# A change to a kernel

A Trainium2 kernel in Tile. Each change is traced through the code before it is run; then its result is given, and at the end why.

## The inputs

From the reference program:

~~~python
D_MODEL = 1024
BATCH = 1
SEQ = 512
DEPTH = 2
N_MIXERS = 4
DN_ALPHA = (2.0 * DEPTH) ** 0.25
DN_BETA = (8.0 * DEPTH) ** -0.25
LN_EPS = 1e-5
GDN_HEADS = 8
GDN_DK = D_MODEL // GDN_HEADS
GDN_DV = D_MODEL // GDN_HEADS
GDN_CONV = 4
GDN_CHUNK = 64
RET_HEADS = 4
RET_DK = D_MODEL // RET_HEADS
RET_DV = 2 * D_MODEL // RET_HEADS
RET_CHUNK = 128
RET_ROPE_BASE = 10000.0
GMLP_CHUNK = 128
GMLP_WIDTH = 2 * D_MODEL
GMLP_GROUPS = 8
SB_HEADS = 16
SB_DH = D_MODEL // SB_HEADS
SB_BLOCK = 128
FFN_HIDDEN = ((8 * D_MODEL // 3 + 255) // 256) * 256
FFN_CONV = 3
F32 = jnp.float32
DEPTH_2 = 1
HG_HEADS = 4
HG_HD = 128
HG_WIDTH = HG_HEADS * HG_HD
HG_CHUNK = 64
NSA_HEADS = 8
NSA_KV_HEADS = 2
NSA_HD = 64
NSA_GROUP = NSA_HEADS // NSA_KV_HEADS
NSA_WIDTH = NSA_HEADS * NSA_HD
NSA_KV_WIDTH = NSA_KV_HEADS * NSA_HD
N_BRANCH = 3
CMP_BLOCK = 32
CMP_STRIDE = 16
CMP_HIDDEN = 256
SLC_BLOCK = 64
SLC_TOPK = 16
SLC_Q_CHUNK = 64
WIN = 512
WIN_Q_BLOCK = 128
ROPE_DIM = NSA_HD // 4
def setup_inputs(seed=0):
    out = dict(first_inputs(seed))
    for name, value in second_inputs(seed + 1).items():
        if name != "x":
            out[name + "_2"] = value
    return out
def setup_inputs(seed=0):
    import zlib
    import numpy as np
    out = dict(_drawn_inputs(seed))
    spreads = {}
    factors = {'cond_b': 8.0,
     'ada_b': 4.429,
     'ffn_conv_b': 8.0,
     'gdn_norm_w': 8.0,
     'norm1_g_2': 6.833,
     'hg_norm_g_2': 22.073,
     'q_norm_g_2': 93.804,
     'k_norm_g_2': 30.593,
     'pe_cmp_2': 200.0,
     'norm2_g_2': 20.198,
     'conv_b_2': 20.775}
    for name, (base, spread) in spreads.items():
        noise = np.random.default_rng([zlib.crc32(name.encode()), seed]).standard_normal(out[name].shape)
        drawn = base * np.exp(spread * noise) if base else spread * noise
        out[name] = __import__('jax').numpy.asarray(drawn.astype(out[name].dtype))
    for name, factor in factors.items():
        out[name] = (out[name] * factor).astype(out[name].dtype)
    return out
~~~

## The kernel

This version passes the check below. Parts that the changes do not touch are left out, as marked.

~~~python
import math
from contextlib import ExitStack
from itertools import chain
import numpy as np
import concourse.bass as bass
import concourse.tile as tile
from concourse import mybir
from concourse._compat import with_exitstack
import concourse._compat as _compat
def _warn_once_fixed(msg, *args, **kwargs):
    kwargs.pop("level", None)
_compat.warn_once_per_call_stack = _warn_once_fixed
# ... lines 13 to 22 left out
OP = mybir.AluOpType
AX = mybir.AxisListType
PSUM = bass.MemoryType.PSUM
P = 128
T = 512
D = 1024
# ... lines 29 to 52 left out
def shape_constants():
# ... lines 54 to 95 left out
    put("gam", g.reshape(P, 4 * T))
# ... lines 97 to 104 left out
def kernel_body(ctx: ExitStack, tc: tile.TileContext, a, out: bass.AP):
# ... lines 106 to 108 left out
    class Engine:
        def __init__(self, eng):
            self.eng, self.last = eng, None
        def __getattr__(self, name):
            f = getattr(self.eng, name)
            def call(*args, **kw):
                r = f(*args, **kw)
                if strict[0] and self.last is not None:
                    nosync(r, self.last)
                self.last = r
                return r
            return call
    V, A, G, PE = [Engine(e) for e in (nc.vector, nc.scalar, nc.gpsimd, nc.tensor)]
    def nosync(later, earlier):
        tc.add_manual_dep(later.ins, earlier.ins.name,
                          mybir.DependencyInfo(mybir.DependencyClass.NoSync, mybir.DependencyReason.DATA), reason="order")
    cpool = ctx.enter_context(tc.tile_pool(name="cpool", bufs=1))
    wpool = ctx.enter_context(tc.tile_pool(name="wpool", bufs=1))
# ... lines 127 to 133 stand in the diff
        name = SETS.get(func)
        if name is None:
            return A.activation(o, i, func, **kw)
        if table[0] != name:
            load = A.preload_act_table_set(name)
            for u in table[2]:
                nosync(load, u)
            table[:3] = [name, load, []]
        r = A.activation(o, i, func, **kw)
        nosync(r, table[1])
        table[2].append(r)
        return r
    UK = 2
    NA, NZ, NB, NT, NQ, NS = 48, 8, 3, 6, 10, 12
    def at(dt=F32, name="at"):
        return apool.tile([P, T], dt, name=name, tag="a", bufs=NA)
    def zt(dt=F32, name="zt"):
        return apool.tile([P, T], dt, name=name, tag="z", bufs=NZ)
    def bt(dt=F32, name="bt"):
        return apool.tile([P, 2, T], dt, name=name, tag="b", bufs=NB)
    def tt(name="tt"):
        return tpool.tile([P, T], F32, name=name, tag="t", bufs=NT)
    def qt(name="qt", dt=F32):
        return tpool.tile([P, P], dt, name=name, tag="q", bufs=NQ)
    def sm(name="sm", n=64):
        return tpool.tile([P, 64], F32, name=name, tag="s", bufs=NS)[:, :n]
    def mmp(name="mm"):
        return psum.tile([P, T], F32, name=name, tag="mm", bufs=4)
    def psp(name="ps"):
        return psum.tile([P, T], F32, name=name, tag="ps", bufs=4)
# ... lines 164 to 189 left out
    ones = cpool.tile([P, P], F32, name="ones")
# ... lines 191 to 202 left out
    for half, src in ((0, vec), (1, vecb)):
# ... lines 204 to 207 left out
    def col(name, k=0, n=1):
        o = VOFF[name] + k
        return vecT[:, o:o + n]
# ... lines 211 to 215 left out
    def wunit(src, k0, nk, c0):
        raw = ahead.pop((k0, c0)) if (k0, c0) in ahead else wload(src, k0, nk, c0)
        tick()
        return split_unit(raw, nk, 256)
    def split_unit(raw, nk, n):
        hi = wpool.tile([P, UK, 256], F32R, name="wh", tag="wh", bufs=3)[:, :nk, :n]
        lo = wpool.tile([P, UK, 256], F32R, name="wl", tag="wl", bufs=3)[:, :nk, :n]
# ... lines 223 to 226 left out
        PE.matmul(ps, w[0], h[0], start=first, stop=False)
        PE.matmul(ps, w[0], h[1], start=False, stop=False)
        pace[1] = PE.matmul(ps, w[1], h[0], start=False, stop=last)
# ... lines 230 to 236 left out
        for _ in dense_gen(*args, **kw):
            pass
    later = []
    def dense_gen(hs, src, groups, evac, feed=None, split_last=False, late_low=False, mid=None):
        if callable(hs):
            hs = hs()
        kt = len(hs) if feed is None else 8
        def products(k, cells):
# ... lines 245 to 251 left out
            for ps, hi, lo in cells:
                PE.matmul(ps, hi, h[0], start=k == 0, stop=False)
                PE.matmul(ps, lo, h[0], start=False, stop=False)
            for ps, hi, lo in cells:
                pace[1] = PE.matmul(ps, hi, h[1], start=False, stop=k == kt - 1)
        for gn, grp in enumerate(groups):
            pss = []
            for g in grp:
                pss.append([(mmp if len(pss) < 2 else psp)() for _ in range(2)])
            held = []
            for k0 in range(0, kt, UK):
                nk = min(UK, kt - k0)
                if len(hs) <= k0:
                    feed(k0)
                us = [wunit(src, k0, nk, g[0]) for g in grp]
                if split_last and gn == len(groups) - 1 and k0 >= kt - 2 * UK:
                    held += [(k0 + k, us[0][0][:, k], us[0][1][:, k]) for k in range(nk)]
                    continue
                for k in range(nk):
                    products(k0 + k, [(pss[gi][n], hi[:, k, n * P:n * P + P], lo[:, k, n * P:n * P + P])
                                      for gi, (hi, lo) in enumerate(us) for n in range(2)])
# ... lines 273 to 277 left out
            if held:
                for n in range(2):
                    for k, hi, lo in held:
                        products(k, [(pss[0][n], hi[:, n * P:n * P + P], lo[:, n * P:n * P + P])])
                    while later:
                        later.pop(0)[1]()
                    for f in evac(grp[0][1] * 2 + n, pss[0][n]) or []:
                        f()
                yield
# ... lines 287 to 313 stand in the diff
        f = tt("hf")
        V.tensor_scalar(f, src, ca, cb, op0=OP.mult, op1=OP.add)
        act(hi, src, AF.Identity, bias=cb, scale=ca)
        table[3] = V.tensor_sub(lo, f, hi)
        return hi, lo
    def feed_split(hs, k0, src, ca, cb):
        if k0:
            for j in (k0, k0 + 1):
                hs.append(affine_split(src(j), ca(j), cb(j)))
            return
        his, los, fs = [at(F32R, "hh") for _ in range(2)], [at(F32R, "hl") for _ in range(2)], [tt("hf") for _ in range(2)]
        was, strict[0] = strict[0], True
        x0 = src(0)
        table[4] = V.tensor_scalar(his[0], x0, ca(0), cb(0), op0=OP.mult, op1=OP.add)
        act(fs[0], x0, AF.Identity, bias=cb(0), scale=ca(0))
        x1 = src(1)
        act(his[1], x1, AF.Identity, bias=cb(1), scale=ca(1))
        V.tensor_sub(los[0], fs[0], his[0])
        V.tensor_scalar(fs[1], x1, ca(1), cb(1), op0=OP.mult, op1=OP.add)
        table[3] = V.tensor_sub(los[1], fs[1], his[1])
        strict[0] = was
        hs += list(zip(his, los))
    def rsqrt_newton(dst, y0, v, eps, tmp):
        V.scalar_tensor_tensor(tmp, y0, -0.5, y0, op0=OP.mult, op1=OP.mult)
        V.scalar_tensor_tensor(tmp, v, eps, tmp, op0=OP.add, op1=OP.mult)
        V.scalar_tensor_tensor(dst, tmp, 1.5, y0, op0=OP.add, op1=OP.mult)
    X = cpool.tile([P, 8, T], F32, name="X")
    ecol = cpool.tile([P, 8], F32, name="ecol")
    e2col = cpool.tile([P, 8], F32, name="e2col")
    act(e2col, col("c_2", 0, 8), AF.Silu)
    mod = [cpool.tile([P, 48], F32, name=f"mod{l}") for l in range(3)]
    def rows_to_cols(ps, nblk, dst, bias, nq=4):
# ... lines 346 to 424 left out
    jobs, late, adps, cnt, pace = [], [], {}, [0], [1, None]
    def paced(ins):
        if pace[1] is not None:
            tc.add_manual_dep(ins.ins, pace[1].ins.name,
                              mybir.DependencyInfo(mybir.DependencyClass.NoSync, mybir.DependencyReason.DATA),
                              reason="pace")
# ... lines 431 to 436 left out
    def ada_step():
# ... lines 438 to 442 left out
        if len(late) > 1 or (late and not jobs):
            (w, e, m, bname, n, k0, acc), aw = late.pop(0)
            if k0 == 0:
                acc.append(wpool.tile([P, T], F32, name="adacc", tag="adacc", bufs=2))
                paced(V.tensor_scalar(acc[0], aw[:, 0], e[:, 0:1], None, op0=OP.mult))
            else:
                V.scalar_tensor_tensor(acc[0], aw[:, 0], e[:, k0:k0 + 1], acc[0], op0=OP.mult, op1=OP.add)
            V.scalar_tensor_tensor(acc[0], aw[:, 1], e[:, k0 + 1:k0 + 2], acc[0], op0=OP.mult, op1=OP.add)
            if k0 == 6:
                q, v = n % 2, n // 2
                if q == 0:
                    adps[0] = psp("pad")
                ps = adps[0]
                PE.matmul(ps[64 * q:64 * q + 64], ones[:, :64], acc[0], start=True, stop=True,
                          tile_position=(0, 64 * q))
                if q == 1:
                    rows_to_cols(ps, 4, m[:, v * 8:(v + 1) * 8], col(bname, v * 8, 8), 2)
    def tick():
        cnt[0] += 1
        if cnt[0] % pace[0] == 0:
            ada_step()
    def ada_finish():
        while jobs or late:
            ada_step()
    def out_x():
        for i in range(4):
            for hf in range(2):
                po = psp("po")
                for k in range(4):
                    PE.transpose(po[:, k * P:(k + 1) * P], X[:, hf * 4 + k, i * P:(i + 1) * P], ident)
                ob = tt("ob")
                if hf:
                    V.tensor_copy(ob, po)
                else:
                    act(ob, po, AF.Copy)
# ... lines 478 to 484 stand in the diff
            sq = s2 if j == 0 else tt("sq")
            act(sq, X[:, j], AF.Square)
            return sq
        def shift():
            pm = psp("pm")
            PE.matmul(pm, ones, s1, start=True, stop=True)
            act(m0, pm, AF.Copy, scale=1.0 / 512)
            for i in range(8):
                V.tensor_sub(X[:, i], X[:, i], m0)
        def squares():
# ... lines 495 to 500 stand in the diff
            p1, p2 = st["p"] = psp("p1"), psp("p2")
            PE.matmul(p1, ones, s1, start=True, stop=False)
            PE.matmul(p2, ones, s2, start=True, stop=False)
        def evac(j, ps):
            V.scalar_tensor_tensor(X[:, j], ps, gcol[:, j:j + 1], X[:, j], op0=OP.mult, op1=OP.add)
            if j == 1:
                G.tensor_tensor(s1, X[:, 0], X[:, 1], op=OP.add)
            elif j in (2, 3, 4, 5):
                G.tensor_tensor(s1, s1, X[:, j], op=OP.add)
# ... lines 510 to 523 stand in the diff
        act(d2, p1, AF.Square, scale=1.0 / D)
        act(dl, p1, AF.Copy, scale=1.0 / D)
        var = tt("var")
        V.scalar_tensor_tensor(var, p2, 1.0 / D, d2, op0=OP.mult, op1=OP.subtract)
        y0 = tt("y0")
        act(y0, var, AF.Ln, bias=eps_l)
        act(y0, y0, AF.Exp, scale=-0.5)
        for j in range(8):
            if j < 2:
                V.tensor_sub(X[:, j], X[:, j], dl)
# ... lines 534 to 539 stand in the diff
        V.tensor_scalar(g1, mod[l][:, s * 8:s * 8 + 8], 1.0 / ALPHA, 1.0 / ALPHA, op0=OP.mult, op1=OP.add)
        return g1
# ... lines 542 to 566 stand in the diff
            if k0 == 6:
                affine()
        return hs, feed
    def conv(ps, dst, taps, bias=None):
        K = len(taps)
        if bias is None:
            act(dst, ps, AF.Identity, scale=taps[K - 1])
        else:
            act(dst, ps, AF.Identity, scale=taps[K - 1], bias=bias)
# ... lines 576 to 582 stand in the diff
            j = tag % 64
            def g0():
                gate[j] = tt("fgate")
                conv(ps, gate[j], [col("ffn_conv_w", l * 66 + t_ * 22 + j) for t_ in range(3)],
                     col("ffn_conv_b", l * 22 + j))
            def u1():
                if 8 <= j < 14:
                    if j % 2 == 0:
                        hidb[0] = bt(F32R, "ulb")
                    hl = hidb[0][:, j % 2]
                else:
                    hl = (zt if j >= 14 else at)(F32R, "ul")
                hid[j] = split(gate[j], (at, lambda *_: hl), ("uh", "ul"))
            if tag < 64:
                return [g0, lambda: act(gate[j], gate[j], AF.Silu)]
            return [lambda: V.tensor_mul(gate[j], gate[j], ps), u1]
        groups = [[(0, 0), (FF, 32)]]
        for g in range(1, 11):
# ... lines 601 to 607 stand in the diff
        ssq = cpool.tile([P, 64], F32, name="ssq")
        def taps(j):
            return [col("gdn_conv_w", t_ * 24 + j) for t_ in range(4)]
        def transposed(src):
            pt = psp("ptr")
            for c in range(4):
                PE.transpose(pt[:, c * P:(c + 1) * P], src[:, c * P:(c + 1) * P], ident)
            return pt
        def ev(tag, ps):
# ... lines 617 to 631 left out
            def s2():
# ... lines 633 to 643 left out
        dense_fm(hs, w, [[(1024, 0), (1280, 1), (1536, 2)], [(1792, 3)]], ev, feed, mid=mid)
        pab = mmp("pab")
        for k0 in range(0, 8, 4):
# ... lines 647 to 650 left out
            hi, lo = split_unit(abw.rearrange("p k n -> p (k n)").rearrange("p (a b) -> p a b", a=2), 2, 256)
            hi, lo = [x.rearrange("p a b -> p (a b)").rearrange("p (k n) -> p k n", k=4) for x in (hi, lo)]
# ... lines 653 to 660 left out
        u, e1, sp = tt("abu"), tt("abe"), tt("abs")
# ... lines 662 to 672 left out
        cc = cpool.tile([P, 10, 32], F32, name="gdncols")
# ... lines 674 to 688 left out
        def l2norm(o):
# ... lines 690 to 692 left out
            y0, tm = sm("y0", 32), sm("tm", 32)
# ... lines 694 to 705 left out
        for i, v in enumerate((row1, gc)):
            hi = rc[:, 32 * i:32 * i + 32]
# ... lines 708 to 716 left out
        def decayed(h, lhs, rhs, roff, dst):
            pk = psp("pk")
            pr = psp("pr")
# ... lines 720 to 723 left out
            PE.matmul(pr.rearrange("p (c t) -> p c t", c=4), dsel[:, u:u + 1].to_broadcast([P, P]), rt, start=False, stop=True)
            for c in range(4):
                cs = slice(c * P, c * P + P)
                PE.matmul(pk[:, cs], lhs[:, cs], rhs[:, cs], start=True, stop=True)
            for c in range(4):
                j = h * 4 + c
                cs = slice(c * P, c * P + P)
                act(arg[:, cs], pr[:, cs], AF.Exp, bias=ngc[:, j:j + 1])
                V.scalar_tensor_tensor(dst[:, cs], pk[:, cs], rk[:, j:j + 1], arg[:, cs], op0=OP.mult, op1=OP.mult)
        U = {}
        diag = bt(name="diag").rearrange("p a (b c) -> p (a b) c", c=32)
        for h in range(8):
# ... lines 736 to 738 left out
            for b in range(4):
                bs = slice(32 * b, 32 * b + 32)
                if b % 2:
                    V.tensor_copy(diag[bs, 4 * h:4 * h + 4, :], u3[bs, :, bs])
                else:
                    act(diag[bs, 4 * h:4 * h + 4, :], u3[bs, :, bs], AF.Copy)
                G.memset(u3[bs, :, bs], 0.0)
        blk = bt(name="blk").rearrange("p a (b c) -> p (a b) c", c=32)
        V.transpose(blk, diag.rearrange("p h t -> p t h"))
        dv = bt(name="dinv").rearrange("p a (b c) -> p (a b) c", c=32)
        tmp = bt(name="dtmp").rearrange("p a (b c) -> p (a b) c", c=32)
        V.memset(dv, 0.0)
        V.memset(dv.rearrange("p a b -> p (a b)")[:, 0:1024:33], 1.0)
        for s in range(31):
            n, m = 31 - s, s + 1
            x_ = tmp.rearrange("p a b -> p (a b)")[:, :n * m].rearrange("p (a b) -> p a b", b=m)
            G.tensor_tensor(x_, blk[:, s + 1:, s].unsqueeze(2).to_broadcast([P, n, m]),
# ... lines 756 to 766 stand in the diff
        VT = {}
        def four(f, lhs, rhs):
            pq = psp("pq")
            for c in range(4):
                cs = slice(c * P, c * P + P)
                PE.matmul(pq[:, cs], lhs[:, cs], rhs[:, cs], start=True, stop=True)
            return f(pq)
        def acopy(pq):
            o = tt("tb")
            act(o, pq, AF.Copy)
# ... lines 777 to 781 left out
        for h in range(8):
            db = dbd[h % 2]
            for b in range(4):
                bs = slice(32 * b, 32 * b + 32)
                V.tensor_copy(db[bs, :, bs], dcm[bs, 4 * h:4 * h + 4, :])
# ... lines 787 to 795 left out
        ada_jobs(a["ada_w"][0], ecol, mod[0], "ada_b0", range(2, 5))
# ... lines 797 to 803 left out
        S = [Sg[:, h * P:(h + 1) * P] for h in range(8)]
# ... lines 805 to 842 left out
        def step(c, h):
            cs, j, h0 = slice(c * P, c * P + P), h * 4 + c, h // 4 * 4
            d = {}
            def s0():
# ... lines 847 to 858 left out
                p1, p2 = mmp("sc1"), psp("sc2")
# ... lines 860 to 876 left out
            def s2():
# ... lines 878 to 910 left out
    def retention(hs, feed):
# ... lines 912 to 920 left out
        def ev_qk(j, ps):
# ... lines 922 to 924 left out
            p1, p2 = held.pop(j - 1), held.pop(j)
            d1, d2 = at(name="rq1"), at(name="rq2")
            m2, m4 = tt("m2"), tt("m4")
            V.tensor_mul(d1, p1, rot[:, 0])
            V.tensor_mul(m2, p2, rot[:, 1])
            G.tensor_tensor(d1, d1, m2, op=OP.subtract)
            V.tensor_mul(d2, p1, rot[:, 1])
            V.tensor_mul(m4, p2, rot[:, 0])
            G.tensor_tensor(d2, d2, m4, op=OP.add)
# ... lines 934 to 937 left out
        dense_fm(hs, w, [order[:2]] + [[o] for o in order[2:]], ev_qk, feed, late_low=True)
        AT = {}
        for h in range(4):
            tiles = [at(name="AT") for _ in range(2)]
            half = at(name="AT2") if h % 2 == 0 else half
            place = {0: tiles[0], 1: tiles[1][:, :384], 3: tiles[1][:, 384:], 2: half[:, (h % 2) * 256:(h % 2) * 256 + 256]}
            for j in range(4):
                n = T - j * P
                ps = psp("rsc")
# ... lines 947 to 951 left out
        vv = {}
        def ev_v(cc):
            def f(i, ps):
                h, hf = cc // 2, cc % 2
                if hf == 0:
                    vv[i, h] = at(name="rv")
# ... lines 958 to 964 stand in the diff
            gate[j] = zt(name="rg") if j < 8 else at(name="rg") if j < 14 else spare[:, j - 14]
            act(gate[j], ps, AF.Silu)
        dense_fm(hs, w, [[(4096 + g * 256, g)] for g in range(8)], ev_g)
        res = []
        for h in range(4):
            o = []
            st, mv, rsd, tm = sm("bst", 24), sm("bmv", 8), sm("brs", 4), sm("btm", 4)
            for i in range(4):
                po = psp("rpo")
# ... lines 974 to 978 left out
                act(oi, po, AF.Copy)
                o.append(oi)
            act(rsd, mv[:, 1:8:2], AF.Ln, bias=eps_r)
            act(rsd, rsd, AF.Exp, scale=-0.5)
            rsqrt_newton(rsd, rsd, mv[:, 1:8:2], eps_r, tm)
            for i in range(4):
                V.tensor_scalar(o[i], o[i], mv[:, 2 * i:2 * i + 1], rsd[:, i:i + 1], op0=OP.subtract, op1=OP.mult)
            for d in range(4):
                pt = psp("rpt")
                for i in range(4):
                    PE.transpose(pt[:, i * P:(i + 1) * P], o[i][:, d * P:(d + 1) * P], ident)
                g = gate[4 * h + d]
# ... lines 991 to 1005 stand in the diff
        act(y0, y0, AF.Exp, scale=-0.5)
        rsqrt_newton(y0, y0, var, eps_r, tm)
        hs = []
        def row(j):
            t_ = tt("xr")
            r = V.tensor_mul(t_, X[:, j], y0)
            if j > 1:
                nosync(r, table[4])
            return t_
# ... lines 1015 to 1020 stand in the diff
            V.scalar_tensor_tensor(X[:, j], ps, mod[2][:, gi * 8 + j:gi * 8 + j + 1], X[:, j],
                                   op0=OP.mult, op1=OP.add)
            if squares is None:
                return
            sq = s2 if j == 0 else tt("sq")
            act(sq, X[:, j], AF.Square)
            if 0 < j < 6:
                V.tensor_add(s2, s2, sq)
            if j == 5:
                squares.append(psp("prms"))
                later.append([1, lambda: PE.matmul(squares[0], ones, s2, start=True, stop=False)])
            if j > 5:
                PE.matmul(squares[0], ones, sq, start=False, stop=j == 7)
        return dense_gen(hs, src, [[(g * 256, g)] for g in range(4)], evac, split_last=squares is not None)
    def residual2(*args):
        for _ in residual_gen(*args):
            pass
    def ffn2(hs, feed):
        gate, hid, hidb = {}, {}, {}
        def taps(j):
            return [col("conv_w_2", t_ * 44 + j) for t_ in range(3)], col("conv_b_2", j)
        def ev(tag, ps):
# ... lines 1043 to 1047 left out
            def u2():
                if 8 <= j < 14:
                    if j % 2 == 0:
                        hidb[0] = bt(F32R, "ulb")
                    hl = hidb[0][:, j % 2]
                else:
                    hl = (zt if j >= 14 else at)(F32R, "ul")
# ... lines 1055 to 1075 left out
        V.tensor_scalar(rn, rn, magic, None, op0=OP.subtract)
# ... lines 1077 to 1082 left out
        V.tensor_scalar(rn, rc, math.pi, None, op0=OP.is_gt)
# ... lines 1084 to 1093 left out
        V.tensor_scalar(gq, gq, 0.125, None, op0=OP.mult)
# ... lines 1095 to 1097 left out
        paced(V.tensor_tensor(ltm, l0, l1, op=OP.max))
# ... lines 1099 to 1108 left out
    def mixer2(hs, feed):
# ... lines 1110 to 1114 left out
        def ev_h(tag, ps):
            kind, h = tag // 8, tag % 8
            if kind == 0:
# ... lines 1118 to 1127 left out
                def s2():
# ... lines 1129 to 1144 left out
        def ev_kv(br):
            def f(i, ps):
                if br == 0:
                    K[i] = at(name="nK")
                    VV[i] = zt(name="nV")[:, :260].rearrange("p (b g d) -> p b g d", b=2, g=2)
                    V.memset(VV[i][:, :, :, 64:65], 1.0)
                act(K[i][:, br * P:(br + 1) * P], ps[:, :P], AF.Copy)
                if br == 0:
                    act(K[i][:, 384:], ps[:, P:], AF.Copy)
                else:
                    act(VV[i][:, br - 1, :, 0:64], ps[:, P:].rearrange("p (g d) -> p g d", g=2), AF.Copy)
                if br == 2:
                    sq = tt("nsq")
                    G.tensor_tensor(sq[:, :384], K[i][:, :384], K[i][:, :384], op=OP.mult)
                    V.tensor_reduce(ssk[:, i * 6:i * 6 + 6], sq[:, :384].rearrange("p (n d) -> p n d", d=64),
                                    axis=AX.X, op=OP.add)
            return f
        def ev_q(hf):
            def f(i, ps):
                if hf == 0:
                    Q[i] = at(name="nQ")
                act(Q[i][:, hf * 256:(hf + 1) * 256], ps, AF.Copy)
                if hf == 1:
                    sq = tt("nsq")
                    G.tensor_tensor(sq, Q[i], Q[i], op=OP.mult)
                    V.tensor_reduce(ssq_[:, i * 8:i * 8 + 8], sq.rearrange("p (n d) -> p n d", d=64),
                                    axis=AX.X, op=OP.add)
            return f
        def nsa_norm(ss, r_):
            n = ss.shape[1]
            V.tensor_scalar(ss, ss, 1.0 / 64, None, op0=OP.mult)
            act(r_, ss, AF.Ln, bias=eps_r)
            act(r_, r_, AF.Exp, scale=-0.5)
            rsqrt_newton(r_, r_, ss, eps_r, sm("ntm", n))
        def rope(x3, n, i):
            cb = rc[:, i, :].unsqueeze(1).to_broadcast([P, n, 8])
            sb = rs[:, i, :].unsqueeze(1).to_broadcast([P, n, 8])
            ts = [sm("rp%d" % u)[:, :n * 8].rearrange("p (n d) -> p n d", d=8) for u in range(4)]
            V.tensor_tensor(ts[0], x3[:, :, 0:8], cb, op=OP.mult)
            V.tensor_tensor(ts[1], x3[:, :, 8:16], sb, op=OP.mult)
            V.tensor_tensor(ts[2], x3[:, :, 8:16], cb, op=OP.mult)
# ... lines 1186 to 1195 stand in the diff
                "p a b -> p (a b)").rearrange("p (k n) -> p k n", k=4)
            V.memset(gw, 0.0)
            SP.dma_start(gw[:, :, :24], rows(w[k0 * P:(k0 + 4) * P, 3328:3352]))
            hi, lo = split_unit(gw.rearrange("p k n -> p (k n)").rearrange("p (a b) -> p a b", a=2), 2, 256)
            hi, lo = [x.rearrange("p a b -> p (a b)").rearrange("p (k n) -> p k n", k=4) for x in (hi, lo)]
            for k in range(4):
                mm3(pg, (hi[:, k], lo[:, k]), hs[k0 + k], k0 + k == 0, k0 + k == 7)
        gz, ge = tt("ngz"), tt("nge")
        act(gz[:32], pg[:32], AF.Copy)
        dense_fm(hs, w, [[(512, 0), (768, 1)]], ev_h)
        V.scalar_tensor_tensor(ge[:32], gz[:32], -1.0, gz[:32], op0=OP.mult, op1=OP.min)
        act(ge[:32], ge[:32], AF.Exp)
        act(ge[:32], ge[:32], AF.Ln, bias=1.0)
        V.scalar_tensor_tensor(ge[:32], gz[:32], 0.0, ge[:32], op0=OP.min, op1=OP.subtract)
        act(ge[:32], ge[:32], AF.Exp)
        pgt = psp("pgt")
        for i in range(4):
            PE.transpose(pgt[:, i * 32:i * 32 + 32], ge[:32, i * P:(i + 1) * P], ident[:32, :32])
        gates = qt("gates").rearrange("p (i n) -> p i n", i=4)
# ... lines 1215 to 1217 left out
        bsel = qt("bsel").rearrange("p (b d) -> p b d", b=2)
        V.memset(bsel, 0.0)
        for br in range(2):
            V.memset(bsel[:, br, 2 + 2 * br:4 + 2 * br], 1.0)
        KT1 = [wpool.tile([P, 2, T], F32R, name="KT1", tag="adaw", bufs=2) for _ in range(2)]
        KT2 = [bt(F32R, "KT2") for _ in range(2)]
        xk = [[at(name="xcmp").rearrange("p (l n) -> p l n", n=64) for _ in range(2)] for _ in range(2)]
        yts = []
        for kv in range(2):
            yts.append(at(name="ycmp"))
        for i in range(4):
# ... lines 1229 to 1239 left out
            pc_ = psp("pcmp")
# ... lines 1241 to 1256 left out
            for src, dst in ((kh, KT1), (kl, KT2)):
                pk = psp("pkt")
                for n in range(4):
                    PE.transpose(pk[:, n * P:(n + 1) * P], src[:, n * P:(n + 1) * P], ident)
                for br in range(2):
                    o = dst[br][:, :, i * P:(i + 1) * P]
                    ps3 = pk[:, br * 256:br * 256 + 256].rearrange("p (g s) -> p g s", g=2)
                    if br:
                        V.tensor_copy(o, ps3)
                    else:
                        act(o, ps3, AF.Copy)
# ... lines 1268 to 1270 left out
        for i in range(4):
# ... lines 1272 to 1275 left out
            for g in range(2):
# ... lines 1277 to 1279 left out
                act(qv[:, :, 0, :], s3, AF.Copy)
                V.tensor_tensor(qv[:, :, 1, :], s3, qv[:, :, 0, :], op=OP.subtract)
                pq = psp("pqT")
                for n in range(4):
                    PE.transpose(pq[:, n * P:(n + 1) * P], qs[:, n * P:(n + 1) * P], ident)
                QT1[i, g] = at(F32R, "QT1")
                act(QT1[i, g], pq, AF.Copy)
        def ev_hi(hf):
            def f(i, ps):
                if hf == 0:
                    hv[i] = at(name="hv")
# ... lines 1291 to 1297 stand in the diff
        def compress():
            nonlocal kc
            for kv in range(2):
                for g in range(2):
                    y = yts[kv][:, g * 256:(g + 1) * 256]
                    for half in range(2):
                        o = xk[kv][half][:, :, g * 32:g * 32 + 31]
                        yy = y[:, half * 8:half * 8 + 248].rearrange("p (n l) -> p l n", l=8)
                        V.tensor_tensor(o, yy, col("pe_cmp_2", kv * 16 + half * 8, 8).unsqueeze(2).to_broadcast([P, 8, 31]),
                                        op=OP.add)
                        V.memset(xk[kv][half][:, :, g * 32 + 31:g * 32 + 32], 0.0)
            yield
            pw = psp("pw1")
            for k0 in range(0, 16, 2):
                raw = []
                for kv in range(2):
                    raw.append(wpool.tile([P, UK, 256], F32, name="wr", tag="wr", bufs=4))
# ... lines 1315 to 1320 left out
            hid = tt("chid")
            act(hid[:, :256], pw[:, :256], AF.Silu)
            yield
            ph = psp("pch")
            for k in range(2):
                PE.transpose(ph[:, k * P:(k + 1) * P], hid[:, k * P:(k + 1) * P], ident)
# ... lines 1327 to 1329 left out
            for kv in range(2):
                w2.append(wpool.tile([P, UK, 256], F32, name="wr", tag="wr", bufs=4)[:, :, :128].rearrange(
# ... lines 1332 to 1352 left out
        def hgrn_head(h):
# ... lines 1354 to 1358 left out
            def job(l):
# ... lines 1360 to 1362 left out
                def s0():
                    x = d[l] = tt("hx")
                    b2 = b.rearrange("p (n w) -> p n w", w=2 * m)
# ... lines 1366 to 1372 left out
                def s2():
# ... lines 1374 to 1386 left out
            def state():
# ... lines 1388 to 1397 left out
                def s2():
# ... lines 1399 to 1406 left out
                def s4():
# ... lines 1408 to 1411 left out
                    S = d["S"] = at(name="hS")
# ... lines 1413 to 1482 left out
        def score_stream():
            for turn, (g, i) in enumerate(turns):
# ... lines 1485 to 1504 left out
                pc_ = mmp("nsc")
# ... lines 1506 to 1537 left out
        def item(g, i, b, j, den, setup):
# ... lines 1539 to 1573 left out
            def s2():
# ... lines 1575 to 1588 left out
        def gather(g):
            for kt in range(2):
# ... lines 1591 to 1594 left out
                hi, lo = at(F32R, "nhi"), at(F32R, "nlo")
# ... lines 1596 to 1619 left out
        for n_, _ in enumerate(compress()):
            next(hd, None)
        side = chain(hd, residual_gen(lambda: [hout[h] for h in range(4)], a["w_out_2"][0], 2))
        for _ in attention(score):
            next(side, None)
        for _ in side:
# ... lines 1626 to 1628 left out
    hs = []
    def feed(k0):
        if k0 == 0:
            first_sum(0)
            first_x(0)
            first_rows(0, hs)
# ... lines 1635 to 1644 left out
    hs = gdn(hs, feed, mid)
    y0 = residual_norm(hs, a["gdn_w_out"], gain_cols(0, 2))
    ada_finish()
    hf = after_norm(y0, 0, 0, 0, 4, 3)
    pace[0] = 3
    ada_jobs(a["ada_w"][0], ecol, mod[0], "ada_b0", range(5, 6))
    ada_jobs(a["ada_w"][1], ecol, mod[1], "ada_b1", range(2))
    y0 = ffn(0, *hf)
    ada_finish()
    hf = after_norm(y0, 0, 1, 1, 1, 0)
    ada_jobs(a["ada_w"][1], ecol, mod[1], "ada_b1", range(2, 6))
    ada_jobs(a["w_ada_2"][0], e2col, mod[2], "b_ada_2", range(6))
    hs = retention(*hf)
# ... lines 1658 to 1667 stand in the diff
    out_x()
_USED = ["x", "cond_w", "ada_w", "ffn_up", "ffn_down", "gdn_w_in", "gdn_a_log", "gdn_dt_bias", "gdn_w_out",
         "ret_w_in", "ret_w_out", "positions_2", "w_ada_2", "w_in_2", "q_norm_g_2", "k_norm_g_2",
         "w_cmp1_2", "w_cmp2_2", "w_out_2", "w_up_2", "w_down_2"]
def build(inputs):
    import concourse.bacc as _bacc
    import concourse.tile as _tile
# ... lines 1675 to 1677 left out
    for name, k in VEC:
        v = np.asarray(inputs["ada_b"])[int(name[-1])] if name in ("ada_b0", "ada_b1") else np.asarray(inputs[name])
        parts.append(v.reshape(k, P))
    parts.append(np.zeros((VROWS - sum(k for _, k in VEC), P), np.float32))
# ... lines 1682 to 1687 left out
    out = nc.dram_tensor("out_0_dram", (1, T, D), F32, kind="ExternalOutput").ap()
# ... lines 1689 to 1696 left out
~~~

## The check

Each version is built for the chip and then run in the instruction-level simulator with its race detector on. The run must end, and the outputs must be finite and agree with the reference within bounds. A version can fail by a data race, a semaphore race, a deadlock, NaN or inf, wrong values, a read of memory that it has not written, or a refusal by the build. The simulator fills memory that was never written with NaN and refuses most reads of bytes that still belong to an earlier tile. Tile gives a tile its slot at its first write; tiles of one tag take their slots in the order in which the code first writes them, while other ready work may be reordered; a deadlock over slots is found when the kernel is built.

## Change 1, to the kernel above

~~~diff
--- before.py
+++ after.py
@@ -127,7 +127,7 @@
     apool = ctx.enter_context(tc.tile_pool(name="apool", bufs=1))
     tpool = ctx.enter_context(tc.tile_pool(name="tpool", bufs=1))
     psum = ctx.enter_context(tc.tile_pool(name="psum", bufs=1, space=PSUM))
-    table = [None, None, [], None, None]
+    table = [None, None, [], None, None, None]
     SETS = {AF.Exp: "natural_log_exp_and_others", AF.Ln: "natural_log_exp_and_others", AF.Silu: "silu_and_others",
             AF.Sin: "silu_and_others"}
     def act(o, i, func, **kw):
@@ -287,27 +287,30 @@
                 continue
             for _ in skew([evac(g[1] * 2 + n, pss[gi][n]) or [] for gi, g in enumerate(grp) for n in range(2)]):
                 pass
-    def dense_tm(hs, src, c0, evac, feed=None):
+    def dense_tm(hs, src, cols, evac, feed=None):
         kt = len(hs) if feed is None else 8
-        ps = [psum.tile([P, T], F32, name="mmt", tag="mm", bufs=4)[:, :256] for _ in range(4)]
+        ps = [psum.tile([P, T], F32, name="mmt", tag="mm", bufs=4) for _ in range(4)]
         for k0 in range(0, kt, UK):
             if len(hs) <= k0:
                 feed(k0)
-            hi, lo = wunit(src, k0, UK, c0)
+            us = [wunit(src, k0, UK, c0) for c0 in cols]
             for k in range(k0, k0 + UK):
-                for i in range(4):
-                    ts = slice(i * P, (i + 1) * P)
-                    hh, hl = hs[k][0][:, ts], hs[k][1][:, ts]
-                    PE.matmul(ps[i], hh, hi[:, k - k0], start=k == 0, stop=False)
-                    PE.matmul(ps[i], hh, lo[:, k - k0], start=False, stop=False)
-                    pace[1] = PE.matmul(ps[i], hl, hi[:, k - k0], start=False, stop=k == kt - 1)
+                for u, (hi, lo) in enumerate(us):
+                    for i in range(4):
+                        ts = slice(i * P, (i + 1) * P)
+                        o = ps[i][:, u * 256:u * 256 + 256]
+                        hh, hl = hs[k][0][:, ts], hs[k][1][:, ts]
+                        PE.matmul(o, hh, hi[:, k - k0], start=k + u == 0, stop=False)
+                        PE.matmul(o, hh, lo[:, k - k0], start=False, stop=False)
+                        pace[1] = PE.matmul(o, hl, hi[:, k - k0], start=False, stop=k == kt - 1 and u == len(us) - 1)
         for i in range(4):
-            evac(i, ps[i])
+            for u in range(len(cols)):
+                evac[u](i, ps[i][:, u * 256:u * 256 + 256])
     def split(src, pool=None, names=("hh", "hl")):
         pool = pool or (at, at)
         hi, lo = pool[0](F32R, names[0]), pool[1](F32R, names[1])
         act(hi, src, AF.Copy)
-        V.tensor_sub(lo, src, hi)
+        table[5] = V.tensor_sub(lo, src, hi)
         return hi, lo
     def affine_split(src, ca, cb):
         hi, lo = at(F32R, "hh"), at(F32R, "hl")
@@ -478,7 +481,7 @@
                 SP.dma_start(out[0, i * P:(i + 1) * P, hf * T:(hf + 1) * T], ob)
     def plus1(dst, src):
         V.tensor_scalar(dst, src, 1.0, None, op0=OP.add)
-    def residual_norm(hs, src, gcol):
+    def residual_norm(hs, src, gcol, more=None):
         s1, s2, m0 = tt("s1"), tt("s2"), tt("m0")
         st = {}
         def square(j):
@@ -495,6 +498,8 @@
             V.scalar_tensor_tensor(s1, m0, -4.0, s1, op0=OP.mult, op1=OP.add)
             for i in range(4):
                 sq = square(i)
+                if more:
+                    more(i, sq)
                 if i:
                     V.tensor_add(s2, s2, sq)
         def sums():
@@ -510,14 +515,19 @@
             if j == 3:
                 later.append([1, shift])
                 later.append([2, squares])
+            if j < 4:
+                return
+            sq = square(j)
             if j in (4, 5):
-                V.tensor_add(s2, s2, square(j))
+                V.tensor_add(s2, s2, sq)
             if j == 5:
                 later.append([2, sums])
             if j > 5:
                 p1, p2 = st["p"]
                 PE.matmul(p1, ones, X[:, j], start=False, stop=j == 7)
-                PE.matmul(p2, ones, square(j), start=False, stop=j == 7)
+                PE.matmul(p2, ones, sq, start=False, stop=j == 7)
+            if more:
+                more(j, sq)
         dense_fm(hs, src, [[(g * 256, g)] for g in range(4)], evac, split_last=True)
         p1, p2 = st["p"]
         d2, dl = tt("d2"), tt("dl")
@@ -534,6 +544,8 @@
             else:
                 G.tensor_tensor(X[:, j], X[:, j], dl, op=OP.subtract)
         rsqrt_newton(y0, y0, var, eps_l, d2)
+        if more:
+            return y0, dl, p1
         return y0
     def gain_cols(l, s):
         g1 = sm("g1", 8)
@@ -542,25 +554,19 @@
     def after_norm(y0, l, which, ml, sc, sh):
         o = (2 * l + which) * 8
         g, b = col("ln_g", o, 8), col("ln_b", o, 8)
-        if ml is not None:
-            ca, cb = sm("ca", 8), sm("cb", 8)
-            V.scalar_tensor_tensor(ca, mod[ml][:, sc * 8:sc * 8 + 8], 1.0, g, op0=OP.add, op1=OP.mult)
-            V.scalar_tensor_tensor(cb, mod[ml][:, sc * 8:sc * 8 + 8], 1.0, b, op0=OP.add, op1=OP.mult)
-            V.tensor_add(cb, cb, mod[ml][:, sh * 8:sh * 8 + 8])
+        ca, cb = sm("ca", 8), sm("cb", 8)
+        V.scalar_tensor_tensor(ca, mod[ml][:, sc * 8:sc * 8 + 8], 1.0, g, op0=OP.add, op1=OP.mult)
+        V.scalar_tensor_tensor(cb, mod[ml][:, sc * 8:sc * 8 + 8], 1.0, b, op0=OP.add, op1=OP.mult)
+        V.tensor_add(cb, cb, mod[ml][:, sh * 8:sh * 8 + 8])
         def affine():
             for j in range(8):
                 r = act(X[:, j], X[:, j], AF.Identity, bias=b[:, j:j + 1], scale=g[:, j:j + 1])
-                if ml is not None:
-                    nosync(r, table[3])
+                nosync(r, table[3])
         def scaled(j):
             r = V.tensor_mul(X[:, j], X[:, j], y0)
             if j > 1:
                 nosync(r, table[4])
             return X[:, j]
-        if ml is None:
-            for j in range(8):
-                V.tensor_mul(X[:, j], X[:, j], y0)
-            return affine()
         hs = []
         def feed(k0):
             feed_split(hs, k0, scaled, lambda j: ca[:, j:j + 1], lambda j: cb[:, j:j + 1])
@@ -576,7 +582,7 @@
         for s in range(1, K):
             V.scalar_tensor_tensor(dst[:, s:], ps[:, :T - s], taps[K - 1 - s], dst[:, s:],
                                    op0=OP.mult, op1=OP.add)
-    def ffn(l, hs, feed):
+    def ffn(l, hs, feed, more=None):
         gate = {}
         hid, hidb = {}, {}
         def ev(tag, ps):
@@ -601,7 +607,7 @@
             groups += [[(g * 256, g)], [(FF + g * 256, 32 + g)]]
         dense_fm(hs, a["ffn_up"][l], groups, ev, feed, late_low=True)
         g2 = gain_cols(l, 5)
-        return residual_norm([hid[j] for j in range(22)], a["ffn_down"][l], g2)
+        return residual_norm([hid[j] for j in range(22)], a["ffn_down"][l], g2, more)
     def gdn(hs, feed, mid):
         w = a["gdn_w_in"]
         kT, qT, zT, vt = {}, {}, {}, {}
@@ -756,11 +762,11 @@
                             dv[:, s, :m].unsqueeze(1).to_broadcast([P, n, m]), op=OP.mult)
             G.tensor_tensor(dv[:, s + 1:, :m], dv[:, s + 1:, :m], x_, op=OP.subtract)
         dense_fm(hs, w, [[(g * 256, 8 + g)] for g in range(4)], ev)
-        dcm = bt(name="dcm").rearrange("p a (b c) -> p (a b) c", c=32)
-        paced(V.transpose(dcm.rearrange("p h u -> p u h"), dv.rearrange("p t u -> p u t")))
         l2norm(32)
         V.tensor_scalar(rq, rq, P ** -0.5, None, op0=OP.mult)
         dense_fm(hs, w, [[(2048 + g * 256, 16 + g)] for g in range(4)], ev)
+        dcm = bt(name="dcm").rearrange("p a (b c) -> p (a b) c", c=32)
+        paced(V.transpose(dcm.rearrange("p h u -> p u h"), dv.rearrange("p t u -> p u t")))
         dbt = bt(name="dbd")
         G.memset(dbt, 0.0)
         dbd = [dbt[:, i].rearrange("p (c t) -> p c t", c=4) for i in range(2)]
@@ -958,7 +964,7 @@
                 act(vv[i, h][:, hf * 256:hf * 256 + 256], ps, AF.Copy)
             return f
         for cc in range(8):
-            dense_tm(hs, w, 2048 + cc * 256, ev_v(cc))
+            dense_tm(hs, w, [2048 + cc * 256], [ev_v(cc)])
         gate = {}
         spare = bt(name="rgb")
         def ev_g(j, ps):
@@ -991,15 +997,9 @@
                 V.tensor_mul(g, g, pt)
                 res.append(split(g))
         return res
-    def rms_split(gname, sc, sh, pr=None):
+    def rms_split(gname, sc, sh, pr):
         ca = sm("ca", 8)
         V.scalar_tensor_tensor(ca, mod[2][:, sc * 8:sc * 8 + 8], 1.0, col(gname, 0, 8), op0=OP.add, op1=OP.mult)
-        if pr is None:
-            pr = psp("prms")
-            for j in range(8):
-                sq = tt("sq")
-                act(sq, X[:, j], AF.Square)
-                PE.matmul(pr, ones, sq, start=j == 0, stop=j == 7)
         var, y0, tm = tt("var"), tt("y0"), tt("tm")
         act(var, pr, AF.Copy, scale=1.0 / D)
         act(y0, pr, AF.Ln, bias=eps_r, scale=1.0 / D)
@@ -1015,6 +1015,73 @@
         def feed(k0):
             feed_split(hs, k0, row, lambda j: ca[:, j:j + 1], lambda j: mod[2][:, sh * 8 + j:sh * 8 + j + 1])
         return hs, feed
+    def norm_norm():
+        g, b = col("ln_g", 24, 8), col("ln_b", 24, 8)
+        cs_ = qt("nncols")[:, :64].rearrange("p (a b) -> p a b", a=8)
+        g2, gb, b2, ca, gca, bca = [cs_[:, i] for i in range(6)]
+        tot, sc_ = cs_[:, 6], cs_[:, 7]
+        V.tensor_mul(g2, g, g)
+        V.tensor_mul(gb, g, b)
+        V.tensor_mul(b2, b, b)
+        for i, x in enumerate((g2, gb, b2)):
+            V.tensor_reduce(tot[:, i:i + 1], x, axis=AX.X, op=OP.add)
+        pc_ = psp("pnn")
+        PE.matmul(pc_[:, :3], ones, tot[:, :3], start=True, stop=True)
+        for i, f in enumerate((1.0 / D, -2.0 / D, 1.0 / D)):
+            V.tensor_scalar(sc_[:, i:i + 1], pc_[:, i:i + 1], f, None, op0=OP.mult)
+        V.tensor_scalar(sc_[:, 3:4], sc_[:, 2:3], 1e-6, None, op0=OP.add)
+        S = [at(name="nn%d" % i) for i in range(3)]
+        p = []
+        def more(j, sq):
+            if j == 4:
+                ada_finish()
+                V.scalar_tensor_tensor(ca, mod[2][:, 8:16], 1.0, col("norm1_g_2", 0, 8), op0=OP.add, op1=OP.mult)
+                V.tensor_mul(gca, ca, g)
+                V.tensor_mul(bca, ca, b)
+            for i, (x, w) in enumerate(((sq, g2), (X[:, j], g2), (X[:, j], gb))):
+                if j == 0:
+                    V.tensor_scalar(S[i], x, w[:, :1], None, op0=OP.mult)
+                else:
+                    V.scalar_tensor_tensor(S[i], x, w[:, j:j + 1], S[i], op0=OP.mult, op1=OP.add)
+            if j == 7:
+                for i in range(3):
+                    p.append(mmp("pn"))
+                    PE.matmul(p[i], ones, S[i], start=True, stop=True)
+        def finish(y0, dl, p1):
+            e1, e2 = S[0], S[1]
+            act(e1, p1, AF.Copy, scale=sc_[:, 0:1])
+            act(e2, p1, AF.Copy, scale=sc_[:, 1:2])
+            V.scalar_tensor_tensor(e1, p[1], -2.0, e1, op0=OP.mult, op1=OP.add)
+            V.tensor_mul(e1, e1, dl)
+            V.tensor_add(e1, e1, p[0])
+            V.scalar_tensor_tensor(e2, p[2], 2.0, e2, op0=OP.mult, op1=OP.add)
+            v, y1 = S[2], tt("y1")
+            V.tensor_mul(v, e1, y0)
+            V.tensor_add(v, v, e2)
+            V.scalar_tensor_tensor(v, v, 1.0 / D, y0, op0=OP.mult, op1=OP.mult)
+            act(y1, v, AF.Ln, bias=sc_[:, 3:4])
+            act(y1, y1, AF.Exp, scale=-0.5)
+            rsqrt_newton(y1, y1, v, sc_[:, 3:4], e2)
+            yy = e1
+            V.tensor_mul(yy, y0, y1)
+            hs = []
+            def row(j, f):
+                c = tt("nc")
+                act(c, y1, AF.Identity, bias=mod[2][:, j:j + 1], scale=bca[:, j:j + 1])
+                r = V.tensor_mul(f, X[:, j], yy)
+                V.scalar_tensor_tensor(f, f, gca[:, j:j + 1], c, op0=OP.mult, op1=OP.add)
+                return r
+            def feed(k0):
+                for j in (k0, k0 + 1):
+                    f = tt("hf")
+                    row(j, f)
+                    hs.append(split(f))
+                if k0 == 6:
+                    for j in range(8):
+                        nosync(G.tensor_tensor(X[:, j], X[:, j], y0, op=OP.mult), table[5])
+                        act(X[:, j], X[:, j], AF.Identity, bias=b[:, j:j + 1], scale=g[:, j:j + 1])
+            return hs, feed
+        return more, finish
     def residual_gen(hs, src, gi, squares=None):
         s2 = tt("s2") if squares is not None else None
         def evac(j, ps):
@@ -1186,10 +1253,10 @@
             V.tensor_tensor(ts[3], x3[:, :, 0:8], sb, op=OP.mult)
             V.tensor_sub(x3[:, :, 0:8], ts[0], ts[1])
             V.tensor_add(x3[:, :, 8:16], ts[2], ts[3])
-        for br in range(3):
-            dense_tm(hs, w, 2560 + br * 256, ev_kv(br), feed)
+        dense_tm(hs, w, [2560, 2816], [ev_kv(0), ev_kv(1)], feed)
+        dense_tm(hs, w, [3072], [ev_kv(2)])
         for hf in range(2):
-            dense_tm(hs, w, 2048 + hf * 256, ev_q(hf))
+            dense_tm(hs, w, [2048 + hf * 256], [ev_q(hf)])
         pg = mmp("png")
         for k0 in range(0, 8, 4):
             gw = wpool.tile([P, UK, 256], F32, name="wr", tag="wr", bufs=4).rearrange(
@@ -1291,7 +1358,7 @@
                 act(hv[i][:, hf * 256:hf * 256 + 256], ps, AF.Copy)
             return f
         for hf in range(2):
-            dense_tm(hs, w, 1024 + hf * 256, ev_hi(hf))
+            dense_tm(hs, w, [1024 + hf * 256], [ev_hi(hf)])
         dense_fm(hs, w, [[(1536, 8)], [(1792, 9)]], ev_h)
         kc = []
         vcm = at(name="vcm")[:, :130].rearrange("p (g d) -> p g d", g=2)
@@ -1658,10 +1725,9 @@
     y0 = residual_norm(hs, a["ret_w_out"], gain_cols(1, 2))
     hf = after_norm(y0, 1, 0, 1, 4, 3)
     tables = small_tables()
-    y0 = ffn(1, *hf)
-    ada_finish()
-    after_norm(y0, 1, 1, None, 0, 0)
-    hs = mixer2(*rms_split("norm1_g_2", 1, 0))
+    more, finish = norm_norm()
+    ys = ffn(1, *hf, more)
+    hs = mixer2(*finish(*ys))
     squares = []
     residual2(hs, a["w_out_2"][0, T:], 2, squares)
     ffn2(*rms_split("norm2_g_2", 4, 3, squares[0]))
~~~

### Trace

**1. The hunks.**
- `table` gains an entry 5.
- `dense_tm` takes a list of columns. Its "mm" banks are used full width, `start=k + u == 0`, and there is one evac per column block. `split` records `table[5]`.
- `residual_norm` gains `more`, called for j 0..3 in `squares` and for j 4..7 in `evac`, and it may return `(y0, dl, p1)`.
- `after_norm` loses its `ml is None` path.
- `ffn` passes `more` on.
- `dcm` (tag "b") and its paced transpose move behind two `dense_fm` calls.
- Callers of `dense_tm` pass lists, and the first two kv branches share one call.
- `rms_split` now requires `pr`.
- New `norm_norm` uses, in its body and in `more`, one "q" tile, three "a" tiles, one "ps" bank and three "mm" banks.
- The tail calls `norm_norm`, and the `ada_finish` after `ffn(1)` moves into `more(4)`.

**2. `dense_tm`, bits and banks.** For cols [2560, 2816], each `ps[i]` is [128,512] F32, which is 2048 bytes and exactly one bank. At k=0, u=0 the first matmul on `ps[i]` has start=True on columns 0..255. At k=0, u=1 the value k+u is 1, so start=False on columns 256..511. Does that half add to stale data? The Trainium skill's PSUM page says a first_mm clears the bits of the whole 2 KiB bank over the quadrants written. M is 128, so all four quadrants are cleared, and the second half then overwrites. At k=1, u=0, k+u is 1, so it accumulates. At k=7, u=1 the stop is set; the same page says the last flag has no effect.

Could a u=1 matmul be issued before the clearing one? Both are TensorE writes in one bank of one tile. The bank tracker gives such a pair queue order, and matmuls complete in program order. With one column, u is always 0 and the flags are k==0 and k==kt-1, as before.

**3. Weight slots.** Two units are live per k0. "wh" and "wl" have three slots each, and `dense_fm` already groups three units, so two fit. "wr" has four.

**4. kv evacuation.** For each i, `evac[0]` is `ev_kv(0)`, which creates `K[i]`, `VV[i]` and writes columns 0..127 and 384..511. Then `ev_kv(1)` writes 128..255. `ev_kv(2)` comes from the second call, where `len(hs)` is 8 and feed is None. It writes 256..383 before `sq[:, :384]` reads. All bytes are written.

**5. Order of `more`.** Is `more(0)` run before `more(4)`? The countdown over `later` is left out (273 to 277). The printed code settles it otherwise: `V.tensor_add(s2, s2, sq)` at j=4 reads `s2`, which only `square(0)` inside `squares` writes. So `squares` must already precede evac 4, or that read would find nothing. Within `squares`, i=0 gives `sq = s2`, and `more(0, s2)` reads it before i=1 changes it, with both on V and tracked. `shift` precedes, so X blocks 0..3 are shifted. Blocks 4..7 are shifted before their residual is added, which is equivalent.

**6. `ada_finish` at j=4.** It drains jobs, so `mod[2]` is complete before `mod[2][:, 8:16]` is read. Its "pad" bank comes from "ps". `p1` and `p2` are allocated only in `sums`, after j=5, and `pm` is read out earlier. The `paced` edge goes to `pace[1]`, a matmul of group 2 or before, already issued in code order. No cycle appears.

**7. The algebra.** With x shifted and d = dl, the second mean square is y0²(Σg²x² − 2dΣg²x + d²Σg²) + 2y0(Σgbx − dΣgb) + Σb², over D. `e1 = p1*sc0` is dΣg²; adding −2p[1], multiplying by d, and adding p[0] gives the bracket. `e2 = p1*sc1` is −2dΣgb, plus 2p[2]. `v = (e1*y0 + e2)*y0/D`. Σb²/D plus 1e-6 enters as the bias and as eps in Newton. This is correct. The sums use X before `dl` is subtracted, since `more(7)` precedes. `row` then uses X after subtraction: X·y0·y1·g·ca + b·ca·y1 + shift, which matches. The index 24 equals (2·1+1)·8.

**8. Operands.** `act(e1, p1, AF.Copy, scale=sc_[:, 0:1])` uses a per-partition scale with Copy. The Trainium skill allows a [128,1] pointer scale to ACTIVATE and says nothing against it for Copy; builder refusal stays a small open risk. V instructions have at most one PSUM tensor: `p[1]` with `e1`, `p[0]` with `e1`, `p[2]` with `e2`. G touches only X and y0, in SBUF. `tot[:, :3]` is written by three reductions before its matmul, and `sc_` columns 0..3 before use.

**9. "mm" slots.** At j=7 three "pn" banks are wanted. The bank of j=6 is freed by evac 6, that of j=7 by the first V instruction of evac 7, and earlier groups are done. Four slots serve three. `mmt` banks are first written after the first feed, and the p tiles are read in `finish` before that. No wait runs backwards.

**10. "t", "a", "q" slots.** "t" has six. During the down product `residual_norm` holds s1, s2, m0 and rotating sq; the extra reader of sq needs no "t" tile. Afterwards d2, dl, var, y0, y1: s1, s2, m0 end with the sums. In `feed`, y0 and y1 are held and hf/nc pairs rotate in four slots. "a" has 48: 22 high parts, 8 low parts (j<8), plus three S, is 33. In `finish` 16 more parts arrive while the 30 retire with the final matmuls, which all precede. "q" has ten: one tile is held through ffn; the count kept by `small_tables` is left out.

**11. X update and `table[5]`.** At k0=6 the eight G multiplies follow the `split` of j=7 by a NoSync edge. A true hazard, V's read of X in `row`, is tracked by the tiles. The edge points to an earlier instruction, and the hf/nc tiles that the `split` of j=7 needs have four "t" slots beside y0 and y1 (step 10), so it closes no loop.

**12. `dcm` move.** dv must stay until the transpose. "b" holds dv plus freed blk/dtmp slots, so dcm and then dbd fit. The intervening `ev` body is left out, but nothing printed there takes a "b" tile. dcm's first reader, `V.tensor_copy(db...)`, is still later.

**13. Weighing.** No fault was found. The riskiest new access is the start=False matmul into columns 256..511, closed by the whole-bank clearing of `start=k + u == 0`. Residual risks are Copy with a pointer scale, and slots in unseen lines. The forecast is a pass.

Verdict before the run: it passes the check (chance of passing: 80 in 100).

### Result

The version passed the check.

## Why change 1 passed

A near version read memory that it had not written, or went out of bounds:

~~~text
RuntimeError: Attempt to read data for sbuf tensor mod2_119 (id: 27) accessed memory that's uninitialized
~~~

From that version to this one:

~~~diff
--- before.py
+++ after.py
@@ -303,5 +303,5 @@
                         PE.matmul(o, hh, hi[:, k - k0], start=k + u == 0, stop=False)
                         PE.matmul(o, hh, lo[:, k - k0], start=False, stop=False)
-                        pace[1] = PE.matmul(o, hl, hi[:, k - k0], start=False, stop=k == kt - 1)
+                        pace[1] = PE.matmul(o, hl, hi[:, k - k0], start=False, stop=k == kt - 1 and u == len(us) - 1)
         for i in range(4):
             for u in range(len(cols)):
@@ -1031,10 +1031,12 @@
             V.tensor_scalar(sc_[:, i:i + 1], pc_[:, i:i + 1], f, None, op0=OP.mult)
         V.tensor_scalar(sc_[:, 3:4], sc_[:, 2:3], 1e-6, None, op0=OP.add)
-        V.scalar_tensor_tensor(ca, mod[2][:, 8:16], 1.0, col("norm1_g_2", 0, 8), op0=OP.add, op1=OP.mult)
-        V.tensor_mul(gca, ca, g)
-        V.tensor_mul(bca, ca, b)
         S = [at(name="nn%d" % i) for i in range(3)]
         p = []
         def more(j, sq):
+            if j == 4:
+                ada_finish()
+                V.scalar_tensor_tensor(ca, mod[2][:, 8:16], 1.0, col("norm1_g_2", 0, 8), op0=OP.add, op1=OP.mult)
+                V.tensor_mul(gca, ca, g)
+                V.tensor_mul(bca, ca, b)
             for i, (x, w) in enumerate(((sq, g2), (X[:, j], g2), (X[:, j], gb))):
                 if j == 0:
~~~

`norm_norm` needs `mod[2][:, 8:16]` to form `ca`, and those columns are filled only as queued ada jobs are worked off. The jobs are queued by `ada_jobs(a["w_ada_2"][0], e2col, mod[2], "b_ada_2", range(6))` before `retention`. `tick` does one `ada_step` per `pace[0]` weight units, and `rows_to_cols` writes `mod[2]` eight columns at a time. The old tail called `ada_finish()` after `ffn(1)`; this change removes that call, so something else must drain the queue.

The passing version reads `mod[2]` inside `more`, at `j == 4`, right after `ada_finish()`, which loops `while jobs or late`. The near version formed `ca`, `gca` and `bca` in the body of `norm_norm()`, which the tail calls before `ffn(1)`, and had no `ada_finish()` there. Its message names `mod2_119` as uninitialized. It does not name the reader, but `V.scalar_tensor_tensor(ca, mod[2][:, 8:16], ...)` is the likely one, as the moved lines show. Tile orders a read after writes already traced; it cannot supply a write that the code issues later. That rule is drawn from the code and the message. The later reads `mod[2][:, j:j+1]` in `row` are covered by the same drain. The `stop` edit does not bear on this message.

The trace in hindsight. The forecast was right. Step 6 had the deciding point: `mod[2]` is complete before `ca` is formed. That order is what the near version lacked, though step 13 ranked the bank clearing as the riskier access.

Step 1 is false in "move behind two `dense_fm` calls": `dcm` already stood after the first, so it moves past only one, and past `l2norm(32)` and the `rq` scaling. Step 5 is inexact in saying that only `square(0)` writes `s2`: the `V.tensor_add(s2, s2, sq)` lines write it too. Each of them reads `s2` first, so the order that step 5 draws still holds.

The pass settles for build and simulator the doubts of steps 8 and 13: `AF.Copy` with a column scale was accepted, and slots sufficed. Steps 5, 6, 10 and 12 touched left-out lines: the `later` countdown, the body of `ada_jobs` and the opening lines of `ada_step`, `small_tables`, and the `ev` body. The chip: not run.

To carry over. When a change moves a read of values produced by queued background work, or removes the call that drains that queue, check that the drain is issued in the code before the first read at its new place.
